# A change to a kernel

A Trainium2 kernel in Tile. Each change is traced through the code before it is run; then its result is given, and at the end why.

## The inputs

From the reference program:

~~~python
D_MODEL = 2048
BATCH = 1
SEQ = 256
DEPTH = 1
HEAD_DIM = 64
N_HEADS_SWA = 16
N_KV_SWA = 2
N_HEADS_FOX = 16
WINDOW = 128
BLOCK = 128
D_FF = 5632
CONV_WIDTH = 3
EPS = 1e-6
D_SWA = N_HEADS_SWA * HEAD_DIM
D_KV_SWA = N_KV_SWA * HEAD_DIM
D_FOX = N_HEADS_FOX * HEAD_DIM
D_MIX = D_SWA + D_FOX
D_IN = D_SWA + 2 * D_KV_SWA + 3 * D_FOX + N_HEADS_FOX
kernel_name = "hymba_swa_sink_fox_alibi_convffn"
_drawn_inputs = setup_inputs
def setup_inputs(seed: int = 0) -> dict:
    key = jax.random.key(seed)
    ks = jax.random.split(key, 17)
    f32 = jnp.float32
    nrm = lambda k, shape, s: jax.random.normal(k, shape, f32) * s
    gain = lambda k, n: 1.0 + 0.05 * jax.random.normal(k, (DEPTH, n), f32)
    return {
        "x": jax.random.normal(ks[0], (BATCH, SEQ, D_MODEL), f32),
        "pre_mix_g": gain(ks[1], D_MODEL),
        "w_in": nrm(ks[2], (DEPTH, D_MODEL, D_IN), D_MODEL ** -0.5),
        "b_forget": 2.0 + 0.5 * jax.random.normal(ks[3], (DEPTH, N_HEADS_FOX), f32),
        "sinks": nrm(ks[4], (DEPTH, N_HEADS_SWA), 1.0),
        "grp_swa_g": gain(ks[5], D_SWA),
        "grp_fox_g": gain(ks[6], D_FOX),
        "w_out": nrm(ks[7], (DEPTH, D_MIX, D_MODEL), D_MIX ** -0.5),
        "post_mix_g": gain(ks[8], D_MODEL),
        "pre_ffn_g": gain(ks[9], D_MODEL),
        "w_up": nrm(ks[10], (DEPTH, D_MODEL, 2 * D_FF), D_MODEL ** -0.5),
        "conv_w": nrm(ks[11], (DEPTH, CONV_WIDTH, 2 * D_FF), CONV_WIDTH ** -0.5),
        "conv_b": nrm(ks[12], (DEPTH, 2 * D_FF), 0.02),
        "w_down": nrm(ks[13], (DEPTH, D_FF, D_MODEL), D_FF ** -0.5),
        "post_ffn_g": gain(ks[14], D_MODEL),
    }
def setup_inputs(seed=0):
    import zlib
    import numpy as np
    out = dict(_drawn_inputs(seed))
    spreads = {}
    factors = {'conv_b': 3.541}
    for name, (base, spread) in spreads.items():
        noise = np.random.default_rng([zlib.crc32(name.encode()), seed]).standard_normal(out[name].shape)
        drawn = base * np.exp(spread * noise) if base else spread * noise
        out[name] = __import__('jax').numpy.asarray(drawn.astype(out[name].dtype))
    for name, factor in factors.items():
        out[name] = (out[name] * factor).astype(out[name].dtype)
    return out
~~~

## The kernel

This version passes the check below. Parts that the changes do not touch are left out, as marked.

~~~python
from contextlib import ExitStack
import concourse.bass as bass
import concourse.tile as tile
from concourse import mybir
from concourse._compat import with_exitstack
from concourse.masks import make_identity
F32 = mybir.dt.float32
F32R = mybir.dt.float32r
BF16 = mybir.dt.bfloat16
AF = mybir.ActivationFunctionType
ALU = mybir.AluOpType
AX = mybir.AxisListType
PSUM = bass.MemoryType.PSUM
DRAM = bass.MemoryType.DRAM
P = 128
S = 256
D = 2048
DFF = 5632
H = 16
KT = D // P
EPS = 1e-6
NEG = -1e30
FHALF = 22
HOLD = 6
SEVENS = (((0, 0, 1, 1, 2, 2), (0, 0, 1, 1, 2, 2)), ((0, 0, 1, 1, 2), (0, 1, 2)))
STORED = (((0, 0, 1), (0, 0, 3), (0, 0, 5), (0, 2, 1), (0, 2, 3), (0, 2, 5), (1, 0, 1)), ((1, 0, 3), (1, 2, 0), (1, 2, 1), (1, 2, 2)))
LOW = (14, 4, 4, 4)
ROOM = 112
@with_exitstack
def hybrid_layer(ctx: ExitStack, tc: tile.TileContext, x, pre_mix_g, w_in, b_forget, sinks,
# ... lines 31 to 34 left out
    xf, of = x[0], out[0]
    w_in, w_out, w_up, w_down = w_in[0], w_out[0], w_up[0], w_down[0]
    conv_w = conv_w[0]
    const = ctx.enter_context(tc.tile_pool(name="const", bufs=1))
    main = ctx.enter_context(tc.tile_pool(name="main", bufs=1))
    wp = ctx.enter_context(tc.tile_pool(name="wp", bufs=4))
    small = ctx.enter_context(tc.tile_pool(name="small", bufs=4))
    ps = ctx.enter_context(tc.tile_pool(name="ps", bufs=1, space=PSUM))
    small.tile([P, ROOM], F32, tag="room", bufs=1, name="room")
    ctx.enter_context(tc.manual_schedule(engines={mybir.EngineType.PE}))
    def bank(tag="acc"):
        return ps.tile([P, 512], F32, tag=tag, bufs=4, name="bank_" + tag)
    now, todo = [0], {}
    def tick():
        now[0] += 1
        for f in todo.pop(now[0], []):
            f()
    def later(n, f):
        todo.setdefault(now[0] + n, []).append(f)
    UNIT = 1024
    WB = 5
    def w_load(src, a, c, pin=False, raw=None):
        if raw is None:
            raw = wp.tile([P, UNIT], F32, tag="raw", bufs=5, name="raw")
        i = sp.dma_start(raw[:, :a * c].rearrange("p (a c) -> p a c", a=a), src)
        if pin:
            tc.keep_in_program_order(i)
        return raw, a, c
    unit, period = [0], [2]
    def w_parts(n, keep=None, held=True):
        if keep and keep[0] is None:
            return keep[1]
        if keep:
            hi, lo = [keep[0].tile([P, UNIT], F32R, tag="h" + x, bufs=keep[1], name="w" + x)
                      for x in ("hi", "lo")]
            return hi[:, :n], lo[:, :n]
        pair = wp.tile([P, 2 * UNIT + 128], F32R, tag="pair", bufs=WB, name="wpair")
# ... lines 72 to 74 left out
        hi, lo = held or (0, 0)
        return pair[:, hi:hi + n], pair[:, UNIT + lo:UNIT + lo + n]
    def w_high(unit, keep=None, held=True):
        raw, a, c = unit
        n = a * c
        hi, lo = w_parts(n, keep, held)
        act.copy(hi, raw[:, :n])
        def low():
            dve.tensor_tensor(lo, raw[:, :n], hi.bitcast(F32), op=ALU.subtract)
        return [x.rearrange("p (a c) -> p a c", a=a) for x in (hi, lo)], low
    def w_split(unit, pin=False, keep=None, begun=None, between=None,
                held=True):
        raw, a, c = unit
        n = a * c
        hi, lo = begun or w_parts(n, keep, held)
        for i in range(2 if between else 1):
            cs = slice(i * 512, i * 512 + 512) if between else slice(0, n)
            if i:
                between()
            if not between or i:
                i1 = act.copy(hi[:, cs], raw[:, cs])
                if pin:
                    tc.keep_in_program_order(i1)
            i2 = dve.tensor_tensor(lo[:, cs], raw[:, cs], hi[:, cs].bitcast(F32), op=ALU.subtract)
            if pin:
                tc.keep_in_program_order(i2)
        return [x.rearrange("p (a c) -> p a c", a=a) for x in (hi, lo)]
    def w_unit(src, a, c, keep=None):
        return w_split(w_load(src, a, c), keep=keep, held=False)
    def w_rows(w, k0, a, c0, c):
        return w[k0 * P:(k0 + a) * P, c0:c0 + c].rearrange("(a p) c -> p a c", p=P)
    ident = const.tile([P, P], F32, tag="ident", name="ident")
    make_identity(nc, ident)
    ones = const.tile([P, P], F32, tag="ones", name="ones")
    pool.memset(ones, 1.0)
    mhalf = const.tile([P, 16], F32, tag="mhalf", name="mhalf")[:, 0:1]
    pool.memset(mhalf, -0.5)
    gpre = const.tile([16, P], F32, tag="gpre", name="gpre")
    act.dma_start(gpre, pre_mix_g.rearrange("o (a p) -> (o a) p", p=P))
    const.tile([P, 112], F32, tag="room", name="room")
    x_in = main.tile([P, 2, D], F32, tag="x", name="x_in")
    xv = xf.rearrange("(t p) c -> p t c", p=P)
    first = [[], []]
    head = wp.tile([P, UNIT], F32, tag="raw", bufs=5, name="raw")
    for i in range(2):
        cs = slice(i * 256, (i + 1) * 256)
        tc.keep_in_program_order(sp.dma_start(x_in[:, :, cs], xv[:, :, cs]))
        tc.keep_in_program_order(
# ... lines 123 to 126 left out
    def first_load(c):
        cs = slice(c * 512, (c + 1) * 512)
        tc.keep_in_program_order(sp.dma_start(x_in[:, :, cs], xv[:, :, cs]))
        for i, c0 in enumerate((1024, 0)):
            first[i].append(w_load(w_rows(w_in, c * 4, 4, c0, 256), 4, 256, True))
    first_load(1)
    junk = main.tile([P, 512], BF16, tag="junk", bufs=1, name="junk")
    dve.memset(junk, 0.0)
    warm = bank()
    def warm_up(n):
        for i in range(n):
            pe.matmul(warm, junk[:, 0:P], junk, start=True, stop=True)
    warm_up(6)
    gcol = const.tile([P, 48], F32, tag="gcol", name="gcol")
    gb = bank("att")
    pe.transpose(gb[:, :16], gpre, ident[:16, :16])
    act.copy(gcol[:, 0:16], gb[:, :16])
    def rstd_of(ssq, n, out_tag):
        v = small.tile([P, 1], F32, tag="rv", name="rv")
        dve.tensor_scalar(v, ssq, 1.0 / n, EPS, op0=ALU.mult, op1=ALU.add)
        r = small.tile([P, 1], F32, tag=out_tag, bufs=2, name=out_tag)
        pool.tensor_tensor(r, v, mhalf, op=ALU.pow)
        return r
    hT = main.tile([P, KT, 512], F32R, tag="hT", name="hT")
    def to_T(srcs, t0, n, g0, pin=False):
        for part in range(2):
            for kt, tb in srcs:
                hi = hT[:, kt, t0:t0 + n]
                gk = gcol[:, g0 + kt:g0 + kt + 1]
                if part == 0:
                    i = act.activation(hi, tb, AF.Copy, scale=gk)
                else:
                    i = dve.scalar_tensor_tensor(hT[:, kt, 256 + t0:256 + t0 + n], tb, gk,
                                                 hi.bitcast(F32), op0=ALU.mult, op1=ALU.subtract)
                if pin:
                    tc.keep_in_program_order(i)
    def diag_of(r):
        dg = small.tile([P, P], F32, tag="diag", bufs=2, name="diag")
        dve.tensor_scalar(dg, ident, r, None, op0=ALU.mult)
        return dg
    def row_of(dgs, bk):
        for t, dg in enumerate(dgs):
            pe.matmul(bk[:, t * P:(t + 1) * P], ones, dg, start=True, stop=True)
        return bk[:, 0:256]
    def unit_T(parts, u, banks, ticks=True, halves=False):
        hi, lo = parts
        def high(a):
            kt = u * 4 + a
            for m, b in enumerate(banks):
                pe.matmul(b, hi[:, a, m * P:(m + 1) * P], hT[:, kt, 0:512], start=(kt == 0),
                          stop=(kt == KT - 1))
        def low(a):
            for m, b in enumerate(banks):
                pe.matmul(b[:, 256:512], lo[:, a, m * P:(m + 1) * P],
                          hT[:, u * 4 + a, 0:256], start=False, stop=False)
        high(0)
        high(1)
        if halves:
            low(0)
            low(1)
        high(2)
        if ticks:
            tick()
        for a in range(2 if halves else 0, 4):
            low(a)
        high(3)
# ... lines 193 to 197 left out
        def get(u):
            if u not in parts:
                parts[u] = w_split(w_load(w_rows(w, u * 4, 4, c0, 256), 4, 256))
            return parts[u]
        def high(u):
            hi = get(u)[0]
            for a in range(4):
                kt = u * 4 + a
                for m, b in enumerate(banks):
                    pe.matmul(b, hi[:, a, m * P:(m + 1) * P], hT[:, kt, 0:512], start=(kt == 0),
                              stop=(last == (0, kt)))
        def low(u):
            lo = get(u)[1]
            for a in range(4):
                for m, b in enumerate(banks):
                    pe.matmul(b[:, 256:512], lo[:, a, m * P:(m + 1) * P],
                              hT[:, u * 4 + a, 0:256], start=False,
                              stop=(last == (1, u * 4 + a)))
# ... lines 216 to 219 left out
    LONG = ((0, 1), (0, 1, 2, 3), (2, 3))
# ... lines 221 to 223 left out
        def get(u):
            if u not in parts:
                parts[u] = w_split(w_load(w_rows(w, u * 4, 4, c0, 256), 4, 256),
                                   held=(16, 80 if parts or runs[0] else 120))
            return parts[u]
# ... lines 229 to 242 left out
    LATE = ((), (0,), (0, 1), (1, 2, 3), (2, 3))
    def both(x, n):
        return x.unsqueeze(1).to_broadcast([P, 2, n])
    def mm3(b, lhs, t, hi, lo, cols, first, last):
        h, l = lhs[:, t * P:(t + 1) * P], lhs[:, 256 + t * P:256 + (t + 1) * P]
        for i, (a, r) in enumerate(((h, hi), (h, lo), (l, hi))):
            pe.matmul(b, a, r[:, cols], start=(first and i == 0), stop=(last and i == 2))
    def split(hi, lo, src):
        act.copy(hi, src)
        dve.tensor_tensor(lo, src, hi.bitcast(F32), op=ALU.subtract)
    with tc.tile_pool(name="mixp", bufs=1) as mp:
        oT = [mp.tile([P, 512], F32R, tag="oT", bufs=16, name=f"oT{j}") for j in range(16)]
        sqs = mp.tile([P, 2, S], F32, tag="sqs", name="sqs")
        att = tc.tile_pool(name="att", bufs=1)
        ap = att.__enter__()
        rpre, dpre = [], []
        sqx = [small.tile([P, 4], F32, tag=f"sqx{t}", bufs=1, name=f"sqx{t}") for t in range(2)]
        def x_part(c, k2s, tag="att"):
            srcs = []
            for k2 in k2s:
                for j in range(2):
                    if tag == "acc" or j == 0:
                        tb = bank(tag)
                    kt = c * 4 + k2 * 2 + j
                    for t in range(2):
                        pe.transpose(tb[:, j * 256 + t * P:j * 256 + (t + 1) * P],
                                     x_in[:, t, kt * P:(kt + 1) * P], ident)
                    srcs.append((kt, tb[:, j * 256:(j + 1) * 256]))
            to_T(srcs, 0, 256, 0, True)
        squares = [(c, t) for c in range(4) for t in range(2)]
        def x_square(n):
            for _ in range(n):
                c, t = squares.pop(0)
                tc.keep_in_program_order(
                    act.activation(junk, x_in[:, t, c * 512:(c + 1) * 512], AF.Square,
                                   accum_out=sqx[t][:, c:c + 1]))
        scr = main.tile([P, 2 * D], F32, tag="y", name="scr")
        rowk, rowq, dist, u0, u1 = (scr[:, i * 256:(i + 1) * 256] for i in range(5))
        rot = [0]
        def scratch():
            rot[0] += 1
            i = 6 + rot[0] % 10
            return scr[:, i * 256:(i + 1) * 256]
        def rows_pre():
            rb = row_of(dpre, bank("att"))
            dve.tensor_copy(rowk, rb)
            act.activation(rowq, rb, AF.Copy, scale=0.125)
        begun = w_parts(UNIT)
        tc.keep_in_program_order(dve.tensor_copy(begun[0][:, 0:512], head[:, 0:512]))
# ... lines 292 to 295 left out
        for u in range(4):
# ... lines 297 to 305 left out
                x_square((2, 3, 2)[u - 1])
            parts = w_split(first[1][u], True)
            if u == 0:
                x_square(1)
            if u < 3:
                x_part(u + 1, (0, 1))
            else:
                for t in range(2):
                    st = small.tile([P, 1], F32, tag="st", name="st")
                    dve.tensor_reduce(st, sqx[t], axis=AX.X, op=ALU.add)
                    rpre.append(rstd_of(st, D, f"rpre{t}"))
                    dpre.append(diag_of(rpre[t]))
                later(2, rows_pre)
            unit_T(parts, u, bq0)
        gst = const.tile([32, P], F32, tag="gpre", name="gst")
        sp.dma_start(gst[0:16, :], pre_ffn_g.rearrange("o (a p) -> (o a) p", p=P))
        sp.dma_start(gst[16:24, :], grp_swa_g.rearrange("o (a p) -> (o a) p", p=P))
        sp.dma_start(gst[24:32, :], grp_fox_g.rearrange("o (a p) -> (o a) p", p=P))
        bfb = const.tile([P, H], F32, tag="bfb", name="bfb")
        sp.dma_start(bfb, b_forget[0].partition_broadcast(P))
        snk = const.tile([P, H], F32, tag="snk", name="snk")
        sp.dma_start(snk, sinks[0].partition_broadcast(P))
        nsnk = const.tile([P, H], F32, tag="nsnk", name="nsnk")
        pool.tensor_scalar(nsnk, snk, -1.0, None, op0=ALU.mult)
        def gains():
            gb2 = bank("att")
            pe.transpose(gb2[:, :32], gst, ident[:32, :32])
            dve.tensor_copy(gcol[:, 16:48], gb2[:, :32])
        later(9, gains)
        pool.iota(dist, pattern=[[-1, 256]], base=P, channel_multiplier=1,
                  allow_small_or_imprecise_dtypes=True)
        pool.affine_select(out=dist, in_=dist, compare_op=ALU.is_ge, fill=-NEG, base=P,
                           pattern=[[-1, 256]], channel_multiplier=1)
        pool.affine_select(out=dist, in_=dist, compare_op=ALU.is_ge, fill=-NEG, base=-1,
                           pattern=[[1, 256]], channel_multiplier=-1)
        for u, base in ((u0, 0), (u1, -P)):
            pool.memset(u, 1.0)
            pool.affine_select(out=u, in_=u, compare_op=ALU.is_ge, fill=0.0, base=base,
                               pattern=[[1, 256]], channel_multiplier=-1)
        vpa = ap.tile([P, 2, 2, P], F32R, tag="vpa", name="vpa")
        vpb = main.tile([P, 2, 2, 8, P], F32R, tag="x", name="vpb")
        NK = 3
        keys = ap.tile([P, 2 * NK, S], F32R, tag="keys", name="keys")
        khi, klo = ([keys[:, i + n, :] for i in range(NK)] for n in (0, NK))
        halves = slice(0, 64), slice(64, 128)
        c_dram = tc.dram_tile([H, S], F32, name="c_dram")
        def evac_sum(b, dst, row):
            c = scratch()
            act.copy(c, b[:, 256:512])
            dve.tensor_tensor(dst, b[:, 0:256], c, op=ALU.add)
            pool.tensor_tensor(dst, dst, row, op=ALU.mult)
        def q_pair(b):
            q = scratch()
            evac_sum(b, q, rowq)
            qh = ap.tile([P, 256], F32R, tag="qh", bufs=6, name="qh")
            ql = ap.tile([P, 256], F32R, tag="ql", bufs=6, name="ql")
            split(qh, ql, q)
            return qh, ql
        def k_pair(b, i):
            k = scratch()
            evac_sum(b, k, rowk)
            split(khi[i], klo[i], k)
        tiles = (1, slice(0, 256)), (0, slice(256, 384))
        def attend(j, q, ki, values, table, h0, sink, at):
            qh, ql = q
            kh, kl = khi[ki], klo[ki]
            st = {}
            def scores():
                p = st["p"]
                sb = [bank("att") for _ in range(2)]
                passes = ((qh, kh), (ql, kh), (qh, kl))
                for cs, t, nk in ((slice(0, 256), 1, 256), (slice(256, 384), 0, P)):
                    for n, (a, b) in enumerate(passes):
                        for e, r in enumerate(halves):
                            pe.matmul(sb[e][:, cs], a[r, t * P:(t + 1) * P], b[r, 0:nk],
                                      start=(n == 0), stop=(n == 2))
                nm = small.tile([P, 2, 2], F32, tag="nm", name="nm")
                for t, cs in tiles:
                    for e in range(2):
                        dve.tensor_tensor_reduce(
                            p[:, e, cs], sb[e][:, cs], p[:, e, cs], -1.0,
                            nsnk[:, h0 + e:h0 + e + 1] if sink else -NEG,
                            ALU.add, ALU.min, nm[:, t, e:e + 1])
                rs = small.tile([P, 2, 2], F32, tag="rs", name="rs")
                if sink:
                    es = small.tile([P, 2, 2], F32, tag="es", name="es")
                    sk = snk[:, h0:h0 + 2].unsqueeze(1).to_broadcast([P, 2, 2])
                    dve.tensor_tensor(es, nm, sk, op=ALU.add)
                    act.activation(es, es, AF.Exp)
                for t, cs in tiles:
                    for e in range(2):
                        act.activation(p[:, e, cs], p[:, e, cs], AF.Exp, bias=nm[:, t, e:e + 1],
                                       scale=-1.0, accum_out=rs[:, t, e:e + 1])
                if sink:
                    dve.tensor_tensor(rs, rs, es, op=ALU.add)
                dve.reciprocal(rs, rs)
                for t, cs in tiles:
                    for e in range(2):
                        dve.tensor_scalar(p[:, e, cs], p[:, e, cs], rs[:, t, e:e + 1], None,
                                          op0=ALU.mult)
            def transposes():
                p = st["p"]
                st["h"] = ap.tile([P, 2, 384], F32R, tag="ph", name="ph")
                st["l"] = ap.tile([P, 2, 384], F32R, tag="pl", name="pl")
                for e in range(2):
                    pb = bank("att")
                    for i, c in enumerate((256, 0, P)):
                        pe.transpose(pb[:, i * P:(i + 1) * P], p[:, e, c:c + P], ident)
                    split(st["h"][:, e, :], st["l"][:, e, :], pb[:, :384])
            def pv():
                ph, pl = st["h"], st["l"]
                o = bank("att")
                ov = o.rearrange("p (e q) -> p e q", e=2)
                passes = ((0, ph), (0, pl)) if sink else ((0, ph), (1, ph), (0, pl))
                for n, (hl, p) in enumerate(passes):
                    pe.matmul(ov, values(hl, 0), p[:, :, 0:256], start=(n == 0), stop=False)
                for n, (hl, p) in enumerate(passes):
                    pe.matmul(ov[:, :, P:256], values(hl, 1), p[:, :, 256:384], start=False,
                              stop=(n == len(passes) - 1))
                sq = ap.tile([P, 256], F32, tag="sqo", bufs=1, name="sqo")
                if sink:
                    half = ap.tile([64, 512], F32, tag="half", bufs=1, name="half")
                    act.copy(half, o[64:128, :])
                    ob = scratch()
                    for e in range(2):
                        cs = slice(e * 256, (e + 1) * 256)
                        dve.tensor_tensor(ob[e * 64:(e + 1) * 64, :], o[0:64, cs], half[:, cs],
                                          op=ALU.add)
                    g = gcol[:, 32 + j:33 + j]
                    hi, lo = oT[j][:, 0:256], oT[j][:, 256:512]
                    act.activation(hi, ob, AF.Copy, scale=g)
                    act.activation(sq, ob, AF.Square)
                    dve.scalar_tensor_tensor(lo, ob, g, hi.bitcast(F32), op0=ALU.mult,
                                             op1=ALU.subtract)
                for e in () if sink else range(2):
                    r = slice(e * 64, (e + 1) * 64)
                    g = gcol[r, 32 + j:33 + j]
                    hi, lo = oT[j][r, 0:256], oT[j][r, 256:512]
                    act.activation(hi, ov[r, e, :], AF.Copy, scale=g)
                    act.activation(sq[r, :], ov[r, e, :], AF.Square)
                    dve.scalar_tensor_tensor(lo, ov[r, e, :], g, hi.bitcast(F32), op0=ALU.mult,
                                             op1=ALU.subtract)
                acc = sqs[:, j // 8, :]
                if j % 8 == 0:
                    pool.tensor_copy(acc, sq)
                else:
                    pool.tensor_tensor(acc, acc, sq, op=ALU.add)
            def tables():
                st["p"] = ap.tile([P, 2, 384], F32, tag="p", bufs=2, name="p")
                table(st["p"])
            for n, f in zip((max(at[0] - 3, 1),) + at, (tables, scores, transposes, pv)):
                later(n, f)
        def swa_pair(p, q, at):
            def table(t):
                for e in range(2):
                    slope = 2.0 ** (-8.0 * (2 * p + e + 1) / H)
                    pool.tensor_scalar(t[:, e, 0:256], dist, -slope, None, op0=ALU.mult)
                    pool.tensor_scalar(t[:, e, 256:384], dist[:, P:256], -slope, None,
                                       op0=ALU.mult)
            attend(p, q, p // 4, lambda hl, t: vpa[:, t, p // 4, :], table, 2 * p, True, at)
        cq = ap.tile([P, 2, H], F32, tag="cq", name="cq")
        def fox_pair(p, q, ki, at):
            def table(t):
                cb = ap.tile([P, 2, 256], F32, tag="cb", bufs=2, name="cb")
                sp.dma_start(cb.rearrange("p e k -> p (e k)"),
                             c_dram[2 * p:2 * p + 2, :].rearrange("e k -> (e k)")
                             .partition_broadcast(P))
                for e in range(2):
                    h = 2 * p + e
                    pool.tensor_scalar(t[:, e, 0:256], cb[:, e, :], -1.0, cq[:, 1, h:h + 1],
                                       op0=ALU.mult, op1=ALU.add)
                    pool.tensor_scalar(t[:, e, 256:384], cb[:, e, 0:P], -1.0, cq[:, 0, h:h + 1],
                                       op0=ALU.mult, op1=ALU.add)
                v = t[:, :, P:384]
                pool.affine_select(out=v, in_=v, compare_op=ALU.is_ge, fill=NEG, base=0,
                                   pattern=[[0, 4], [-1, P]], channel_multiplier=1)
            attend(8 + p, q, ki, lambda hl, t: vpb[:, hl, t, p, :], table, 2 * p, False, at)
        def stages(n, m):
            return n, n + 4 + 4 * m, n + 8 + 4 * m
        def kv_a():
            k32 = scratch()
            evac_sum(bkv[0], k32, rowk)
            ksw = scratch()
            sp.dma_start(ksw[64:128, :], k32[0:64, :])
            sp.dma_start(ksw[0:64, :], k32[64:128, :])
            for i, (e_src, o_src) in enumerate(((k32, ksw), (ksw, k32))):
                for r, src in zip(halves, (e_src, o_src)):
                    split(khi[i][r, :], klo[i][r, :], src[r, :])
            v32 = scratch()
            evac_sum(bkv[1], v32, rowk)
            def v_T():
                vb = bank("att")
                for t in range(2):
                    pe.transpose(vb[:, t * P:(t + 1) * P], v32[:, t * P:(t + 1) * P], ident)
                vv = vb[:, :256].rearrange("p (t k d) -> p t k d", t=2, k=2)
                split(vpa[:, :, :, 0:64], vpa[:, :, :, 64:128], vv)
            later(3, v_T)
        kv_a()
        for g in range(4):
            if g == 0:
                b2 = bq0
            else:
                b2 = [bank(), bank()]
                proj_T(w_in, g * 256, b2)
            for m in range(2):
                swa_pair(2 * g + m, q_pair(b2[m]), stages(6 + 8 * g, m))
        z = ap.tile([P, 2, H], F32, tag="z", name="z")
        for p0, npair, cols in ((0, 3, 384), (3, 3, 384), (6, 2, 272)):
            b2 = [bank(), bank()]
            c0 = 3328 + p0 * P
            per = 3 if cols == 272 else 2
            for k0 in range(0, KT, per):
                na = min(per, KT - k0)
                hi, lo = w_unit(w_rows(w_in, k0, na, c0, cols), na, cols)
                for a in range(na):
                    kt = k0 + a
                    for t, b in enumerate(b2):
                        mm3(b[:, :cols], hT[:, kt, 0:512], t, hi[:, a, :], lo[:, a, :],
                            slice(0, cols), kt == 0, kt == KT - 1)
                    if kt % 4 != 0:
                        tick()
            for t, b in enumerate(b2):
                bv = b[:, :npair * P].rearrange("p (j c) -> p j c", c=P)
                vh, vl = vpb[:, 0, t, p0:p0 + npair, :], vpb[:, 1, t, p0:p0 + npair, :]
                act.activation(vh, bv, AF.Copy, scale=rpre[t])
                dve.scalar_tensor_tensor(vl, bv, rpre[t], vh.bitcast(F32), op0=ALU.mult,
                                         op1=ALU.subtract)
                if cols == 272:
                    dve.scalar_tensor_tensor(z[:, t, :], b[:, 256:272], rpre[t], bfb,
                                             op0=ALU.mult, op1=ALU.add)
        az = ap.tile([P, 2, H], F32, tag="az", name="az")
        act.activation(az, z, AF.Abs)
        act.activation(az, az, AF.Exp, scale=-1.0)
        act.activation(az, az, AF.Ln, bias=1.0)
        lf = ap.tile([P, 2, H], F32, tag="lf", name="lf")
        dve.scalar_tensor_tensor(lf, z, 0.0, az, op0=ALU.min, op1=ALU.subtract)
        def cumsum():
            cb0 = bank("att")
            pe.matmul(cb0[:H, 0:256], lf[:, 0, :], u0, start=True, stop=False)
            pe.matmul(cb0[:H, 0:256], lf[:, 1, :], u1, start=False, stop=True)
            cT = scr[0:H, 1280:1536]
            dve.tensor_copy(cT, cb0[:H, 0:256])
            sp.dma_start(c_dram, cT)
            cb1 = bank("att")
            pe.matmul(cb1[:, 0:H], u0[:, 0:P], lf[:, 0, :], start=True, stop=True)
            pe.matmul(cb1[:, H:2 * H], u0[:, P:256], lf[:, 0, :], start=True, stop=False)
            pe.matmul(cb1[:, H:2 * H], u1[:, P:256], lf[:, 1, :], start=False, stop=True)
            dve.tensor_copy(cq, cb1[:, 0:2 * H].rearrange("p (t h) -> p t h", t=2))
        later(7, cumsum)
        def group_rstd(i, into):
            gbk = bank("att")
            for t in range(2):
                pe.matmul(gbk[:, t:t + 1], sqs[:, i, t * P:(t + 1) * P], ones[:, 0:1],
                          start=True, stop=True)
            for t in range(2):
                into.append(rstd_of(gbk[:, t:t + 1], 1024, f"rg{i}{t}"))
        rstd_a, rstd_b = [], []
        later(18, lambda: group_rstd(0, rstd_a))
        for g in range(4):
            bq = [bank(), bank()]
            proj_T(w_in, 1280 + g * 256, bq)
            qs = [q_pair(b) for b in bq]
# ... lines 568 to 574 left out
        mix_sb = main.tile([P, 2, D], F32, tag="y", name="mix_sb")
        mix = [[mix_sb[:, t, n * 512:(n + 1) * 512] for n in range(4)] for t in range(2)]
        def out_half(half, evac, chunks):
            for n in chunks:
                b2 = [bank(), bank()]
                for u in range(4):
                    hi, lo = w_unit(w_rows(w_out, half * 8 + u * 2, 2, n * 512, 512), 2, 512)
                    for a in range(2):
                        k = u * 2 + a
                        for t in range(2):
                            mm3(b2[t], oT[half * 8 + k], t, hi[:, a, :], lo[:, a, :],
                                slice(0, 512), k == 0, k == 7)
                        tick()
                for t, b in enumerate(b2):
                    evac(t, n, b)
        def evac_a(t, n, b):
            act.activation(mix[t][n], b, AF.Copy, scale=rstd_a[t])
        out_half(0, evac_a, range(4))
        att.__exit__(None, None, None)
        hold = tc.tile_pool(name="hold", bufs=1)
        hp = hold.__enter__()
        gbc = hp.tile([P, D], F32, tag="gbc", name="gbc_mix")
        sp.dma_start(gbc, post_mix_g[0].partition_broadcast(P))
        x_sb = main.tile([P, 2, D], F32, tag="x", name="x_sb")
        for t in range(2):
            sp.dma_start(x_sb[:, t, :], xf[t * P:(t + 1) * P, :])
        msq = [small.tile([P, 5], F32, tag=f"msq{t}", bufs=1, name=f"msq{t}") for t in range(2)]
        def evac_b(t, n, b, h=None):
            i, cs = (n, slice(0, 512)) if h is None else (4 if h else n,
                                                          slice(h * 256, h * 256 + 256))
            m = mix[t][n][:, cs]
            dve.scalar_tensor_tensor(m, b[:, cs], rstd_b[t], m, op0=ALU.mult, op1=ALU.add)
            act.activation(junk[:, cs], m, AF.Square, accum_out=msq[t][:, i:i + 1])
            pool.tensor_tensor(m, m, gbc[:, n * 512:(n + 1) * 512][:, cs], op=ALU.mult)
        out_half(1, evac_b, range(2))
        hT2 = main.tile([P, KT, 512], F32R, tag="hT", name="hT2")
        hT = hT2
        dffn, rmix = [], []
        sq2 = [small.tile([P, 4], F32, tag=f"sqm{t}", bufs=1, name=f"sqm{t}") for t in range(2)]
        def mix_rstd(t):
            st = small.tile([P, 1], F32, tag="st", name="st_m")
            dve.tensor_reduce(st, msq[t][:, 0:4 + t], axis=AX.X, op=ALU.add)
            rmix.append(rstd_of(st, D, f"rmix{t}"))
        def residual(t, n):
            xs = x_sb[:, t, n * 512:(n + 1) * 512]
            dve.scalar_tensor_tensor(xs, mix[t][n], rmix[t], xs, op0=ALU.mult, op1=ALU.add)
        def turn(t, n):
            tb = bank("att")
# ... lines 623 to 626 left out
            def high():
                for kt, b in kts:
                    act.activation(hT[:, kt, t * P:(t + 1) * P], b, AF.Copy,
                                   scale=gcol[:, 16 + kt:17 + kt])
            def low(some=slice(0, 4)):
                for kt, b in kts[some]:
                    dve.scalar_tensor_tensor(hT[:, kt, 256 + t * P:256 + (t + 1) * P], b,
                                             gcol[:, 16 + kt:17 + kt],
                                             hT[:, kt, t * P:(t + 1) * P].bitcast(F32),
                                             op0=ALU.mult, op1=ALU.subtract)
            return high, low
        def x_squares(t):
            for n in range(4):
                act.activation(junk, x_sb[:, t, n * 512:(n + 1) * 512], AF.Square,
                               accum_out=sq2[t][:, n:n + 1])
        def out_cols(n, t, cs):
            b = bank()
            for k, hi, lo in kept[n]:
                mm3(b[:, cs], oT[8 + k], t, hi, lo, cs, k == 0, k == 7)
            return b
        order = tc.manual_schedule(engines={mybir.EngineType.Activation, mybir.EngineType.DVE,
                                            mybir.EngineType.Pool})
        order.__enter__()
        whole = slice(0, 512)
        kept = {2: [], 3: []}
        pieces = []
# ... lines 653 to 664 left out
        def gate_unit(u):
            (hi, lo), low = w_high(w_load(w_rows(w_up, u * 4, 4, 0, 256), 4, 256))
            gate.extend((hi[:, i, :], lo[:, i, :]) for i in range(4))
            return low
# ... lines 669 to 680 left out
        for _, low in turns:
            low()
        evac_b(1, 2, out_cols(2, 1, slice(0, 256)), 0)
        lows[1]()
        turns = [turn(0, 2), turn(0, 3)]
        for high, _ in turns:
            high()
        turns[0][1]()
        evac_b(1, 2, out_cols(2, 1, slice(256, 512)), 1)
        turns[1][1](slice(0, 2))
        x_squares(0)
        mix_rstd(1)
        turns[1][1](slice(2, 4))
        for n in range(4):
            residual(1, n)
        hold.__exit__(None, None, None)
    with tc.tile_pool(name="ffn", bufs=1) as fp:
        cst = fp.tile([88, 4, P], F32, tag="cst", name="cst")
# ... lines 699 to 701 left out
        cw = fp.tile([P, 4, 88], F32, tag="cw", name="cw")
        rowf = fp.tile([P, 256], F32, tag="rowf", name="rowf")
        def ffn_tables():
            for t in range(2):
                st2 = small.tile([P, 1], F32, tag="st", name="st_x")
                dve.tensor_reduce(st2, sq2[t], axis=AX.X, op=ALU.add)
                dffn.append(diag_of(rstd_of(st2, D, f"rffn{t}")))
            def rows():
                cbk = bank("att")
                for k in range(4):
                    pe.transpose(cbk[:, k * 88:(k + 1) * 88], cst[:, k, :], ident[:88, :88])
                dve.tensor_copy(cw.rearrange("p k c -> p (k c)"), cbk[:, :352])
                dve.tensor_copy(rowf, row_of(dffn, bank("att")))
            return rows
        NU = 3
        ubuf = [fp.tile([P, 2, 258], F32, tag=f"u{i}", name=f"u{i}") for i in range(NU)]
        for u in ubuf:
            pool.memset(u[:, :, 0:2], 0.0)
        fp.tile([P, 8], F32, tag="gap", name="gap")
        cnt = [0]
        x_dram = tc.dram_tile([2 * P, D], F32, name="x_dram")
        def rows_of(b):
            u = ubuf[cnt[0] % NU]
            cnt[0] += 1
            if type(b) is list:
                for m, x in enumerate(b):
                    c = fp.tile([P, 256], F32, tag="cs", bufs=1, name="cs")
                    act.copy(c, x[:, 256:512])
                    dve.tensor_tensor(u[:, m, 2:258], x[:, 0:256], c, op=ALU.add)
                    pool.tensor_tensor(u[:, m, 2:258], u[:, m, 2:258], rowf, op=ALU.mult)
            else:
                dve.tensor_tensor(u[:, :, 2:258], b.rearrange("p (m c) -> p m c", m=2),
                                  both(rowf, 256), op=ALU.mult)
            return [u[:, m, :] for m in range(2)]
        def conv(u, ch, y):
            act.activation(y, u[:, 2:258], AF.Identity, bias=cw[:, 3, ch:ch + 1],
                           scale=cw[:, 2, ch:ch + 1])
            dve.scalar_tensor_tensor(y, u[:, 1:257], cw[:, 1, ch:ch + 1], y, op0=ALU.mult,
                                     op1=ALU.add)
            dve.scalar_tensor_tensor(y, u[:, 0:256], cw[:, 0, ch:ch + 1], y, op0=ALU.mult,
                                     op1=ALU.add)
            return y
        in_dram = {}
        def stage(half, n, u, start, step, room):
            k = half * FHALF + u * 2
            t = in_dram[half, n, u] = tc.dram_tile([P, 4, 512], F32, name="t_dram")
            src = w_down[k * P:(k + 2) * P, n * 512:(n + 2) * 512].rearrange(
                "(a p) (b c) -> p a b c", p=P, b=2)
            for i, j in enumerate((slice(0, 256), slice(256, 512))):
                b = []
                def load(j=j, b=b):
                    b.append(room())
                    for a in range(2):
                        tc.keep_in_program_order(
                            sp.dma_start(b[0][:, 2 * a:2 * a + 2, :], src[:, a, :, j]))
                def add(b=b):
                    b11, b12, b21, b22 = (b[0][:, i, :] for i in range(4))
                    for y, p, q in ((b11, b12, b11), (b12, b22, b12), (b22, b22, b11),
                                    (b21, b21, b22)):
                        tc.keep_in_program_order(dve.tensor_tensor(y, p, q, op=ALU.subtract))
                def store(j=j, b=b):
                    tc.keep_in_program_order(sp.dma_start(t[:, :, j], b[0]))
# ... lines 764 to 766 left out
        def first_gate():
            banks = [bank(), bank()]
            def v(x, t):
                return x.rearrange("p (h t c) -> p h t c", h=2, t=2)[:, :, t, :]
            def each(kts):
                for kt in kts:
                    for m, b in enumerate(banks):
                        yield kt, b, slice(m * P, (m + 1) * P)
            def gate_high(t, *kts):
                for kt, b, ms in each(range(*kts)):
                    pe.matmul(v(b, t), gate[kt][0][:, ms], v(hT[:, kt, 0:512], t),
                              start=(t == 0 and kt == 0), stop=False)
            def gate_low(u):
                for kt, b, ms in each(range(u * 4, u * 4 + 4)):
                    pe.matmul(b[:, 256:512], gate[kt][1][:, ms], hT[:, kt, 0:256],
                              start=False, stop=(kt == KT - 1))
# ... lines 783 to 798 left out
        ysq = [small.tile([P, 5], F32, tag=f"ysq{t}", bufs=1, name=f"ysq{t}") for t in range(2)]
        gbf = None
        for half in range(2):
            G = [fp.tile([P, 512], F32R, tag="G", bufs=FHALF, name=f"G{j}")[:, 0:512]
# ... lines 803 to 806 left out
            def sums_at(u):
                w, at = 384 if u < least else 512, 768 * min(u, least) + 1024 * max(u - least, 0)
                if not u:
                    sums.append(main.tile([P, 4096], F32R, tag="x", name="sums"))
                if at + 2 * w <= 4096:
                    x = sums[0][:, at:at + 2 * w]
                else:
                    x = fp.tile([P, UNIT], F32R, tag="gb1", name="more")[:, 0:2 * w]
                sums.append((x[:, :w], x[:, w:]))
                return w, *sums[-1]
            for g in range(FHALF // 2):
# ... lines 818 to 828 left out
                yy = fp.tile([P, 4, 256], F32, tag="yy", bufs=2, name="yy")
# ... lines 830 to 837 left out
                for m, u in enumerate(rows_of(bv)):
                    y = conv(u, 44 + c0 // P + m, yy[:, 2 + m, :])
                    dve.tensor_tensor(y, y, gates[m], op=ALU.mult)
                    ys.append(y)
                if g < most:
# ... lines 843 to 845 left out
                    s = fp.tile([P, 512], F32, tag="s", name="s")
                    (a11, a21), (a12, a22) = [(y[:, 0:P], y[:, P:256]) for y in ys]
                    s2, s3, s4, s1 = (s[:, i * P:i * P + P] for i in range(4))
                    if g < least:
                        s1 = a21
                    pool.tensor_tensor(s3, a11, a21, op=ALU.subtract)
                    pool.tensor_tensor(s1, a21, a22, op=ALU.add)
                    pool.tensor_tensor(s2, s1, a11, op=ALU.subtract)
                    pool.tensor_tensor(s4, a12, s2, op=ALU.subtract)
                for m, y in enumerate(ys):
                    gt = G[g * 2 + m]
# ... lines 857 to 860 left out
                if not g:
                    if half:
                        room = lambda: fp.tile([P, 4, 256], F32, tag="gb0", name="staged")
                    else:
                        four_of = main.tile([P, 4, 4, 256], F32, tag="y", name="staged")
# ... lines 866 to 870 left out
            if half == 1:
                rest = main.tile([P, KT, 512], F32R, tag="hT", name="rest")
                whole, halves = slice(0, 512), [slice(0, 256), slice(256, 512)]
            assert not todo
            if not half:
                y_sb = main.tile([P, 2, D], F32, tag="y", name="y_sb")
            gains, downs = [], []
            def down(t, n, b, gain=None):
                ys = y_sb[:, t, n * 512:(n + 1) * 512]
                downs.append(dve.tensor_tensor(ys, b, ys, op=ALU.add))
                if half:
                    act.activation(junk, ys, AF.Square, scale=D ** -0.5,
                                   accum_out=ysq[t][:, n:n + 1])
                    (gain or pool.tensor_tensor)(
                        ys, ys, gbf[n // 2][:, n % 2 * 512:(n % 2 + 1) * 512], op=ALU.mult)
            LAST = FHALF // 2 - HOLD
            def products(b, held, hi, lo, opened, closes=False):
                for i, (x, r) in enumerate(((held[0], hi), (held[0], lo), (held[1], hi))):
                    pe.matmul(b, x, r, start=b not in opened and not i,
                              stop=closes and i == 2)
                opened.append(b)
            def parts_of(k, t):
                return G[k][:, t * P:(t + 1) * P], G[k][:, 256 + t * P:256 + (t + 1) * P]
            def split_into(dst, src, n):
                hi, lo = (x[:, :n * 512] for x in dst)
                split(hi, lo, src[:, :n * 512])
                return [(hi[:, i:i + 512], lo[:, i:i + 512]) for i in range(0, n * 512, 512)]
            def seven(n, u, last, banks, opened):
# ... lines 899 to 901 left out
                if t is None:
                    top, low = [w_load(w_rows(w_down, k + i, 1, n * 512, 1024), 1, 1024, raw=x)[0]
                                for i, x in enumerate((None, fp.tile(
# ... lines 905 to 913 left out
                if t is None:
                    b11, b12, b21, b22 = (x[:, i:i + 512] for x in (top, low) for i in (0, 512))
                    for y, p, q in ((b11, b12, b11), (b12, b22, b12), (b22, b22, b11),
                                    (b21, b21, b22)):
                        made = dve.tensor_tensor(y, p, q, op=ALU.subtract)
                        if n and not u and y is b11:
                            tc.add_manual_dep(
# ... lines 921 to 927 left out
                def others():
                    if t is None:
                        one, two = top, low
                    else:
                        own = None if tail else fp.tile([P, UNIT], F32, tag="gb0", name="two")
# ... lines 933 to 941 left out
            def four(n, u, pair, opened):
                hi, lo = w_unit(w_rows(w_down, half * FHALF + u * 2, 2, n * 512, 512), 2, 512)
                for i in range(2):
                    for t in range(2):
                        products(pair[t], parts_of(u * 2 + i, t), hi[:, i, :], lo[:, i, :], opened,
                                 u == FHALF // 2 - 1 and i == 1)
            def fold(n, a, c, d, f):
                y11, y12, y21, y22 = (y_sb[:, t, m * 512:(m + 1) * 512] for t in range(2)
                                      for m in (n, n + 1))
                if half == 0:
                    act.copy(y11, a)
                    dve.tensor_tensor(y22, c, y11, op=ALU.add)
                    dve.tensor_tensor(y12, d, y22, op=ALU.add)
                    dve.tensor_tensor(y21, f, y22, op=ALU.add)
                    dve.tensor_tensor(y22, d, y21, op=ALU.add)
                else:
                    s = fp.tile([P, 512], F32, tag="s", name="s")
                    act.copy(s, a)
                    dve.tensor_tensor(y11, a, y11, op=ALU.add)
                    dve.tensor_tensor(s, c, s, op=ALU.add)
# ... lines 962 to 967 left out
            for n in (0, 2):
# ... lines 969 to 974 left out
                for i in range(FHALF // 2 - len(at)):
# ... lines 976 to 988 left out
                    if i == max((0, *at)):
                        if gains:
                            past = small.tile([P, 1], F32, tag="ry", bufs=2, name="past")
                            tc.keep_in_program_order(
                                pool.tensor_scalar(past, y_sb[:, 1, 1536:1537], 1.0, None,
                                                   op0=ALU.mult))
                        for args, kw in gains:
                            tc.keep_in_program_order(pool.tensor_tensor(*args, **kw))
                    if tail and i == (at[-1] + 4 if at else 0):
                        b1 = [bank("att"), bank("att")]
                        for x, cs in zip(b1, halves):
                            pe.matmul(x[:, cs], G[0][:, 0:P], G[0][:, 0:256], start=True,
                                      stop=False)
                            act.copy(x[:, cs], y_sb[:, 1, 1536:2048][:, cs])
                if half and not tail:
                    gbf = [fp.tile([P, UNIT], F32, tag=f"gb{i}", name=f"gbc_ffn{i}")
                           for i in range(2)]
                    for i, x in enumerate(gbf):
                        cs = slice(i * UNIT, (i + 1) * UNIT)
                        sp.dma_start(x, post_ffn_g[0, cs].partition_broadcast(P))
                later_on = None if tail else lambda *args, **kw: gains.append((args, kw))
# ... lines 1010 to 1014 left out
        def before_last(t, n):
            st = small.tile([P, 1], F32, tag="st", name="st_y")
            dve.tensor_reduce(st, ysq[t][:, 0:n], axis=AX.X, op=ALU.add)
            v = small.tile([P, 1], F32, tag="rv", name="rv")
            dve.tensor_scalar(v, st, EPS, None, op0=ALU.add)
            return v
        def rstd_y(t, n, v):
            v2 = small.tile([P, 1], F32, tag="rv", name="rv")
            dve.tensor_tensor(v2, ysq[t][:, n:n + 1], v, op=ALU.add)
            r = small.tile([P, 1], F32, tag="ry", bufs=2, name="ry")
            pool.tensor_tensor(r, v2, mhalf, op=ALU.pow)
            return r
        def square(t, i, b, cs):
            act.activation(junk[:, cs], b[:, cs], AF.Square, scale=D ** -0.5,
                           accum_out=ysq[t][:, i:i + 1])
        def gained(ys, b, cs):
            dve.tensor_tensor(ys, b[:, cs], gbf[1][:, 512:][:, cs], op=ALU.mult)
        def finish(t, cs, r, q, y=None):
            dve.scalar_tensor_tensor(y_sb[:, t, cs], y_sb[:, t, cs] if y is None else y, r,
                                     x_sb[:, t, cs], op0=ALU.mult, op1=ALU.add)
            q.dma_start(of[t * P:(t + 1) * P, cs], y_sb[:, t, cs])
        held = []
        for u in range(len(at), FHALF // 2):
# ... lines 1038 to 1041 left out
            for i in range(2):
# ... lines 1043 to 1045 left out
                if u < LAST:
                    for x, cs in zip(b1, halves):
                        mm3(x[:, cs], G[k], 1, *args[1:], cs, False, False)
                else:
                    held.append(args)
        x_sb = main.tile([P, 2, D], F32, tag="x", name="x_end")
# ... lines 1052 to 1061 left out
        for n in range(4):
            finish(0, slice(n * 512, (n + 1) * 512), r, sp)
        last = fp.tile([P, 256], F32, tag="cs", bufs=1, name="last")
        for h in range(2):
            if h:
                v = before_last(1, 4)
            for k, hi, lo in held:
                mm3(b1[h][:, halves[h]], G[k], 1, hi, lo, halves[h], False, k == FHALF - 1)
            square(1, 3 + h, b1[h], halves[h])
            if h:
                r = rstd_y(1, 4, v)
            gained(last if h else y_sb[:, 1, 1536:1792], b1[h], halves[h])
        for i, n in enumerate((512, 512, 512, 256, 256)):
            c = (0, 512, 1024, 1536, 1792)[i]
            finish(1, slice(c, c + n), r, (sp, act)[i % 2], last if i == 4 else None)
_INS = ['x', 'pre_mix_g', 'w_in', 'b_forget', 'sinks', 'grp_swa_g', 'grp_fox_g', 'w_out',
        'post_mix_g', 'pre_ffn_g', 'w_up', 'conv_w', 'conv_b', 'w_down', 'post_ffn_g']
_OUTS = [((1, 256, 2048), 'float32')]
def kernel(**inputs):
# ... lines 1081 to 1087 left out
    for name in _INS:
        a = _np.ascontiguousarray(inputs[name])
        arrays[f"in_{name}_dram"] = a
        args.append(nc.dram_tensor(f"in_{name}_dram", a.shape, _mybir.dt.from_np(a.dtype), kind="ExternalInput").ap())
    for i, (shape, dtype) in enumerate(_OUTS):
        dt = _mybir.dt.from_np(_np.dtype(dtype))
        args.append(nc.dram_tensor(f"out_{i}_dram", shape, dt, kind="ExternalOutput").ap())
# ... lines 1095 to 1100 left out
~~~

## The check

Each version is built for the chip and then run in the instruction-level simulator with its race detector on. The run must end, and the outputs must be finite and agree with the reference within bounds. A version can fail by a data race, a semaphore race, a deadlock, NaN or inf, wrong values, a read of memory that it has not written, or a refusal by the build. The simulator fills memory that was never written with NaN and refuses most reads of bytes that still belong to an earlier tile. Tile gives a tile its slot at its first write; tiles of one tag take their slots in the order in which the code first writes them, while other ready work may be reordered; a deadlock over slots is found when the kernel is built.

## Change 1, to the kernel above

~~~diff
--- before.py
+++ after.py
@@ -423,28 +423,23 @@
                     pe.matmul(ov[:, :, P:256], values(hl, 1), p[:, :, 256:384], start=False,
                               stop=(n == len(passes) - 1))
                 sq = ap.tile([P, 256], F32, tag="sqo", bufs=1, name="sqo")
+                ob = scratch()
                 if sink:
                     half = ap.tile([64, 512], F32, tag="half", bufs=1, name="half")
                     act.copy(half, o[64:128, :])
-                    ob = scratch()
                     for e in range(2):
                         cs = slice(e * 256, (e + 1) * 256)
                         dve.tensor_tensor(ob[e * 64:(e + 1) * 64, :], o[0:64, cs], half[:, cs],
                                           op=ALU.add)
-                    g = gcol[:, 32 + j:33 + j]
-                    hi, lo = oT[j][:, 0:256], oT[j][:, 256:512]
-                    act.activation(hi, ob, AF.Copy, scale=g)
-                    act.activation(sq, ob, AF.Square)
-                    dve.scalar_tensor_tensor(lo, ob, g, hi.bitcast(F32), op0=ALU.mult,
-                                             op1=ALU.subtract)
-                for e in () if sink else range(2):
-                    r = slice(e * 64, (e + 1) * 64)
-                    g = gcol[r, 32 + j:33 + j]
-                    hi, lo = oT[j][r, 0:256], oT[j][r, 256:512]
-                    act.activation(hi, ov[r, e, :], AF.Copy, scale=g)
-                    act.activation(sq[r, :], ov[r, e, :], AF.Square)
-                    dve.scalar_tensor_tensor(lo, ov[r, e, :], g, hi.bitcast(F32), op0=ALU.mult,
-                                             op1=ALU.subtract)
+                else:
+                    for e, r in enumerate(halves):
+                        act.copy(ob[r, :], ov[r, e, :])
+                g = gcol[:, 32 + j:33 + j]
+                hi, lo = oT[j][:, 0:256], oT[j][:, 256:512]
+                act.activation(hi, ob, AF.Copy, scale=g)
+                act.activation(sq, ob, AF.Square)
+                dve.scalar_tensor_tensor(lo, ob, g, hi.bitcast(F32), op0=ALU.mult,
+                                         op1=ALU.subtract)
                 acc = sqs[:, j // 8, :]
                 if j % 8 == 0:
                     pool.tensor_copy(acc, sq)
~~~

### Trace

1. The diff in order.
- `ob = scratch()` moves above `if sink:`. Every `pv` now takes one 256-column slice of `scr` (tile tag "y" of pool `main`) and advances `rot`.
- In the sink branch, the gain, square and low-part lines leave the branch with unchanged text.
- The loop `for e in () if sink else range(2)` goes. An `else` branch does `act.copy(ob[r, :], ov[r, e, :])` for the two partition halves.
- The common tail writes `hi`, `sq` and `lo` from `ob` over 128 partitions. It touches `oT[j]`, `gcol`, `sq`, and the "att" bank only through the copies.

2. Sink pairs, j = 0..7. `ob` is still obtained once per call. `half` and the two DVE adds are unchanged, so the slice number for a given call is the same. The tail lines are identical. Nothing changes in value here.

3. Fox pairs, j = 8..15, values. Old: `hi[r] = ov[r, e]*g[r]`, `sq[r] = ov[r, e]^2`, `lo = ov*g - hi`. New: `ob[0:64] = ov[0:64, 0, :]` and `ob[64:128] = ov[64:128, 1, :]`, followed by the same formulas. `halves` is `slice(0, 64), slice(64, 128)`, equal to the old `r`. All 128 partitions and 256 columns of `ob` are written before the tail reads them. The copy is F32 to F32, so the numbers agree.

4. Legality. ACT reads PSUM and writes SBUF, which the PSUM page of the Trainium skill permits. Partition starts 0 and 64 match between input and output. The DVE op now has `ob` and `hi` both in SBUF, both starting at partition 0, so they share a quadrant. Names: `ob`, `halves` and `scratch` are all in the enclosing scope. No refusal appears from operands.

5. Does the extra rotation overwrite a live slice? `i = 6 + rot % 10` gives columns 1536..4095 of `scr`. `rowk..u1` occupy 0..1279 and `cT` occupies 1280..1535, so none overlap. Slices in `evac_sum`, `q_pair` and `k_pair` are consumed by code that follows directly. The one deferred reader is `v_T`, three ticks after `kv_a`, long before any fox `pv`. A fox `ob` is consumed inside its own call. Values inside `scr` survive the rotation.

6. How long must `scr` itself live? `scr = main.tile([P, 2 * D], F32, tag="y", name="scr")` sits in `main`, opened with `bufs=1`. Later comes `mix_sb = main.tile([P, 2, D], F32, tag="y", name="mix_sb")`, the same tag with a single slot. The first write of `mix_sb` is `act.activation(mix[t][n], b, AF.Copy, scale=rstd_a[t])` in `evac_a`, at the end of chunk n = 0 of `out_half(0, ...)`. That write needs the slot, so it needs `scr` released, and the release depends on every accessor of `scr`. In the old code, what touched `scr` late? `q_pair` and `k_pair` calls in the last fox g, `cumsum` (`u0`, `u1`, `cT`) at tick 7 after the v projection, and sink `pv` calls. Fox `table` reads `cb` and `cq`, and the old fox `pv` read only `ov`. So no accessor of `scr` had to come from a fox stage.

7. Where do fox `pv` calls land? Lines 568 to 574, which call `fox_pair`, and the body of `proj_T` are left out, so exact ticks are not readable. Bounds from printed lines: `stages(n, m)` returns `n, n + 4 + 4 * m, n + 8 + 4 * m`. If the last pair (g = 3, m = 1) uses it, its `pv` is at least 12 ticks after scheduling. `later` is relative to `now`, and the last `q_pair` follows the last query `proj_T`. After that the printed ticks are those of `out_half(0)`: one per u and a, thus 4*2 = 8 per chunk and 32 in all. `evac_a(t, 0, b)` is issued after tick 8, so tick 12 or later is past it.

8. A count by hand, taking 4 ticks per `proj_T` (one per unit; an estimate). Let N0 be the tick at `kv_a`.
- Sink group g starts at N0 + 4g + 6 + 8g. The last sink `pv` (g = 3, m = 1) is at N0 + 12 + 30 + 12 = N0 + 54.
- The v projection ticks for kt % 4 != 0: 12 per group, 36 in all, giving N0 + 48. `cumsum` runs at N0 + 55.
- Four fox projections bring N0 + 64, the start of `out_half(0)`.
- Fox scores follow `cumsum`, since `table` loads `c_dram`. Eight pairs at the sink spacing of about 4 to 8 ticks put the last `pv` near N0 + 90 or later.
- Chunks end at N0 + 72, 80, 88, 96. Several fox `pv` calls therefore lie after the evacuation of chunk 0, and the last ones probably in chunk 3.

9. Correction to step 8: exact placement is not needed for every pair. One fox `pv` following chunk 2's matmuls is enough to form a cycle. `att.__exit__` after `out_half(0)` shows that the stages must be finished by then.

10. Follow the wait. ACT's `evac_a(0, 0, b)` needs the "y" slot. The slot waits for the last accessor of `scr`, now the tail reads of `ob` in the final fox `pv`. Those need the copies out of `ov`, which need the PE matmuls of that `pv`. PE is under `tc.manual_schedule(engines={mybir.EngineType.PE})`, so its order is the code order, and those matmuls stand behind the first matmuls of chunk 2. `bank()` has tag "acc", `bufs=4`; each chunk takes two. Chunks 0 and 1 fill all four. Chunk 2's first matmul needs a bank released by `evac_a` of chunk 0 or 1, and that write waits for the slot. The circle is: mix_sb slot -> fox `ob` -> PE `pv` -> chunk 2 matmul -> "acc" bank -> `evac_a` chunk 0 or 1 -> mix_sb slot.

11. Could free reordering of ACT or DVE break it? They may run the copies early only once `ov` exists, and PE order holds `ov` back. The other "y" user has no second buffer. No reorder opens the circle.

12. Remaining places. `sq` has bufs=1, with the same readers as before. The "att" bank is released after the two copies, earlier than before. Engine sharing of `o` is ACT only for fox pairs, so no new bank conflict appears. SBUF size is unchanged.

13. Weighing. Arithmetic, operands and rotation hold. The new `scr` access from fox `pv` outlives the point where `mix_sb` takes over its only slot. The remaining doubt is the unseen fox tick offsets. Stale data under another tile would be the alternative form, but the release waits on all accessors, so the forecast is a slot deadlock, found at build.

Verdict before the run: it deadlocks (chance of passing: 5 in 100).

### Result

The version deadlocked.

~~~text
DeadlockException: Deadlock detected!
Tile x_sb_3377 (needed by I-3378, InstDMACopy from kernel.py::595) is waiting for a slot of tag 'x' of pool 'main' (bufs=1); all of that tag's slots are held by vpb_433.
Tile mix_sb_2923 (needed by I-3086, InstActivation from kernel.py::586) is waiting for a slot of tag 'y' of pool 'main' (bufs=1); all of that tag's slots are held by scr_137.
Tile bank_acc_3202 (needed by I-3209, InstMatmult from kernel.py::249) is waiting for a slot of tag 'acc' of pool 'ps' (bufs=4); all of that tag's slots are held by bank_acc_2924, bank_acc_2925, bank_acc_3088, bank_acc_3089.
Tile wpair_3320 (needed by I-3321, InstTensorCopy from kernel.py::95) is waiting for a slot of tag 'pair' of pool 'wp' (bufs=5); all of that tag's slots are held by wpair_3206, wpair_3237, wpair_3254, wpair_3282, wpair_3303.
Tile raw_3418 (needed by I-3419, InstDMACopy from kernel.py::59) is waiting for a slot of tag 'raw' (without tag= or offset=, a tile's tag is its name) of pool 'wp' (bufs=5); all of that tag's slots are held by raw_3318, raw_3335, raw_3352, raw_3384, raw_3401.
If the tiles on a line above must be live at the same time, raise bufs= for their tag or give some of them another tag.
  line 1090, in kernel: with _tile.TileContext(nc) as tc:
~~~

## Trying a fix

Step 10 found it: `mix_sb_2923` (I-3086) waits for `scr_137`, while `bank_acc_3202` (I-3209) waits behind `bank_acc_2924`, `bank_acc_2925`, `bank_acc_3088` and `bank_acc_3089`. Fox pairs need an `ob` outside `scr`; tag "half" of pool `att` already reserves enough bytes.

~~~diff
--- before.py
+++ after.py
@@ -424,5 +424,5 @@
                               stop=(n == len(passes) - 1))
                 sq = ap.tile([P, 256], F32, tag="sqo", bufs=1, name="sqo")
-                ob = scratch()
+                ob = scratch() if sink else ap.tile([P, 256], F32, tag="half", bufs=1, name="ob")
                 if sink:
                     half = ap.tile([64, 512], F32, tag="half", bufs=1, name="half")
~~~

Fox `pv` no longer touches `scr`, so its slot can free for `mix_sb` as before the change. A fox `ob` takes 1024 bytes per partition in the 2048-byte slot of `half`, so no space is added. Each user of that tag is written and read within one `pv`, which should create no circle. The remaining risk is a schedule change from the single slot and the added ACT copies; a pass is likely. Chance of passing: 90 in 100.

The patched version passed the check.

The pass confirms that taking the fox `ob` off `scr` removes the deadlock. It does not show which fox `pv` came last, and the patched version was not run on a chip. The patch cures the fault for the check and keeps the shared tail with its ACT copies. It gives up the shared rotation: with `bufs=1`, the next fox pair's copies wait until the previous `ob` has been read. With the patch, no stage that `attend` defers for a fox pair takes `scratch()`; the fox `q_pair` still does, before its stages.

## Why change 1 failed

A tile is released only after all its accessors, and a later tile of the same one-slot tag cannot be written before that. This is how Tile generates releases; the single slot is the `bufs=1` of `main`. Before the change, fox `pv` read `ov` directly and touched `scr` nowhere, so `scr` could be released without it. With the change, `mix_sb` waits for a fox `pv` that stands in PE order behind a matmul of chunk 2, and that matmul waits for an "acc" bank that only `evac_a` of chunk 0 or 1, which both write `mix_sb`, can free. The message does not name the `pv` that closes the circle, and the fox scheduling lines are left out. The waits on 'pair' and 'raw', and probably 'x', are further waiters behind the stalled order.

On a chip. The build stops while the instructions are being ordered, so no program exists and nothing reaches a chip.

The trace in hindsight. Steps 6 and 10 decided it, and both hold: the first found the shared slot, the second closed the circle through the "acc" banks. Recounted: slices span columns 1536 to 4095; the v projection gives 3 * 12 = 36 ticks; `out_half(0, ...)` gives 4 * 8 = 32. Steps 7 to 9 rest on left-out lines: 4 ticks per `proj_T` and the fox offsets were estimates. Step 8 is also wrong to count only four fox projections: those are the queries, from column 1280 to 2303 of `w_in`, and the fox keys, columns 2304 to 3327, need projections of their own in left-out lines. Its later ticks are therefore not reliable, but the circle does not need them. The result confirms the deadlock without confirming those ticks.

To carry over. When a change makes a deferred stage use a shared scratch tile, find the next tile of that tag and check whether the stage has to wait for that tile's first write, through data, an engine's order, other slots or a chain of these. Here the four "acc" banks and the PE code order tied the two together.
